# A change to a kernel

A Trainium2 kernel in Tile. Each change is traced through the code before it is run; then its result is given, and at the end why.

## The inputs

From the reference program:

~~~python
D_MODEL = 1024
BATCH = 1
SEQ = 256
DEPTH = 2
N_META = 16
CHUNK = 128
PAD = CHUNK
ROPE_THETA = 10000.0
EPS = 1e-6
LB_FLOOR = 1e-30
RET_HEADS = 4
RET_DK = 128
RET_DV = 256
HG_HEADS = 8
HG_DK = 128
HG_DV = 128
DA_HEADS = 8
DA_DH = 64
DA_DV = 2 * DA_DH
N_BRANCH = 3
BRANCH_WIDTH = 1024
D_FF = 2816
CONV_W = 3
Q_BLOCK = 128
MASK_VALUE = -1e30
RET_QK_W = RET_HEADS * RET_DK
RET_V_W = RET_HEADS * RET_DV
HG_K_W = HG_HEADS * HG_DK
HG_V_W = HG_HEADS * HG_DV
DA_QK_W = DA_HEADS * 2 * DA_DH
DA_V_W = DA_HEADS * DA_DV
IN_SPLITS = (RET_QK_W, RET_QK_W, RET_V_W, RET_V_W, HG_K_W, HG_K_W, HG_V_W, HG_V_W, DA_QK_W, DA_QK_W, DA_V_W, N_BRANCH * D_MODEL)
IN_WIDTH = sum(IN_SPLITS)
F32 = jnp.float32
kernel_name = 'hybrid_retention_hgrn2_diffattn_block'
_drawn_inputs = setup_inputs
def setup_inputs(seed: int = 0) -> dict:
    key = jax.random.key(seed)
    ks = jax.random.split(key, 16)
    def nrm(k, shape, scale):
        return jax.random.normal(k, shape, F32) * scale
    return {
        'x': nrm(ks[0], (BATCH, SEQ, D_MODEL), 1.0),
        'meta': nrm(ks[1], (N_META, D_MODEL), 1.0),
        'norm_mix_g': 1.0 + nrm(ks[2], (DEPTH, D_MODEL), 0.02),
        'w_in': nrm(ks[3], (DEPTH, D_MODEL, IN_WIDTH), D_MODEL ** -0.5),
        'w_branch': nrm(ks[4], (DEPTH, N_BRANCH, BRANCH_WIDTH, D_MODEL), BRANCH_WIDTH ** -0.5),
        'w_out': nrm(ks[5], (DEPTH, D_MODEL, D_MODEL), D_MODEL ** -0.5),
        'hg_lb': nrm(ks[6], (DEPTH, HG_K_W), 0.1),
        'da_lambda': nrm(ks[7], (DEPTH, 4, DA_DH), 0.1),
        'da_subln_g': 1.0 + nrm(ks[8], (DEPTH, DA_DV), 0.02),
        'norm_ffn_g': 1.0 + nrm(ks[9], (DEPTH, D_MODEL), 0.02),
        'w_ffn_in': nrm(ks[10], (DEPTH, D_MODEL, 2 * D_FF), D_MODEL ** -0.5),
        'ffn_conv_w': nrm(ks[11], (DEPTH, CONV_W, 2 * D_FF), CONV_W ** -0.5),
        'ffn_conv_b': nrm(ks[12], (DEPTH, 2 * D_FF), 0.01),
        'w_ffn_out': nrm(ks[13], (DEPTH, D_FF, D_MODEL), D_FF ** -0.5),
        'norm_final_g': 1.0 + nrm(ks[14], (D_MODEL,), 0.02),
    }
def setup_inputs(seed=0):
    import zlib
    import numpy as np
    out = dict(_drawn_inputs(seed))
    spreads = {}
    factors = {'da_subln_g': 4.753,
     'norm_ffn_g': 2.723,
     'ffn_conv_b': 5.683,
     'norm_final_g': 8.311,
     'hg_lb': 8.0}
    for name, (base, spread) in spreads.items():
        noise = np.random.default_rng([zlib.crc32(name.encode()), seed]).standard_normal(out[name].shape)
        drawn = base * np.exp(spread * noise) if base else spread * noise
        out[name] = __import__('jax').numpy.asarray(drawn.astype(out[name].dtype))
    for name, factor in factors.items():
        out[name] = (out[name] * factor).astype(out[name].dtype)
    return out
~~~

## The kernel

This version passes the check below. Parts that the changes do not touch are left out, as marked.

~~~python
import bisect
import heapq
import math
from contextlib import ExitStack
import numpy as np
import concourse.bass as bass
import concourse.tile as tile
from concourse import mybir
F32 = mybir.dt.float32
F32R = mybir.dt.float32r
U8 = mybir.dt.uint8
AF = mybir.ActivationFunctionType
ALU = mybir.AluOpType
PSUM = bass.MemoryType.PSUM
ADD, SUB, MUL = ALU.add, ALU.subtract, ALU.mult
P = 128
DEPTH = 2
META = 16
SEQ = 256
T = META + SEQ
D = 1024
KD = D // P
FF = 2816
FK = FF // P
EPS = 1e-6
THETA = 10000.0
RET_HEADS, RET_DK = 4, 128
DA_DH = 64
MASKED = -1e30
LEVELS = (64, 32, 16, 8, 4, 2, 1)
TAIL = T - 2 * P
BANK = 512
CHUNK_TILES = 8
SLOTS = 14
LEAD = 6.0
MARGIN = 12.0
EARLY = 12.0
DEFER = 4
WARM = 11
MARKS = "+!*"
LATE = 3
BASE = {"rq": 0, "rk": 4, "rv": 8, "rg": 16, "hq": 24, "hf": 32, "hi": 40, "hg": 48,
        "dq": 56, "dk": 64, "dv": 72, "m0": 80, "m1": 88, "m2": 96}
def _pairs(name, lo, hi):
    return [(name, j) for j in range(lo, hi)]
ORDER = (
# ... lines 47 to 68 left out
def _ktiles(name):
    return FK if name == "fo" else KD
# ... lines 71 to 88 left out
STREAM = sum(2 * _ktiles(n) for n, _ in ORDER if n[0] not in MARKS)
def _rope_perm(d):
    out = []
    for q in range(d // 32):
        out += list(range(16 * q, 16 * q + 16))
        out += list(range(d // 2 + 16 * q, d // 2 + 16 * q + 16))
    return np.array(out)
def _columns(name, tile_):
    c = np.arange(tile_ * P, (tile_ + 1) * P)
    if name in ("rq", "rk"):
        return c[_rope_perm(128)]
    if name in ("dq", "dk"):
        p = _rope_perm(64)
        return c[np.concatenate([p, 64 + p])]
    return c
# ... lines 104 to 106 left out
        tiles = sum(_turns(li), [])
# ... lines 108 to 122 left out
def _rope_tables(d, reps):
    f = np.float32
    inv = f(THETA) ** (-np.arange(0, d, 2, dtype=f) / f(d))
    ang = np.arange(T, dtype=f)[None, :] * inv[:, None].astype(f)
    cos, sin = np.cos(ang).astype(f), np.sin(ang).astype(f)
    perm = _rope_perm(d)
    c = np.concatenate([cos, cos])[perm]
    s = np.concatenate([-sin, sin])[perm]
    return np.tile(c, (reps, 1)), np.tile(s, (reps, 1))
C_COS_R, C_SIN_R, C_COS_D, C_SIN_D, C_MASK, C_IDENT, C_OWN, C_DECT, C_FIRST, C_SUM, C_MAP, C_END = \
    np.cumsum([0, T, T, T, T, T, P, P, P, 4 * META, 4 * META, 2]).tolist()
def _constants():
# ... lines 135 to 142 left out
    def decay(keys, queries):
        gap = (queries[None, :] - keys[:, None]).astype(f)
        d = np.exp(lg[None, :, None] * np.maximum(gap, 0)[:, None, :]) * f(RET_DK ** -0.5)
        return np.where(gap[:, None, :] >= 0, d, 0).astype(f)
# ... lines 147 to 150 left out
        rows = slice(i * TAIL, (i + 1) * TAIL)
        c[rows, C_DECT + i * TAIL : C_DECT + (i + 1) * TAIL] = inside[:, i % RET_HEADS]
    hd, m, q = k[:, None] // (2 * META), k[:, None] // META % 2, k[:, None] % META
    to, key = k[None, : 4 * META] // META, k[None, : 4 * META] % META
# ... lines 155 to 157 left out
    def level(s, keys, queries):
        q, key = np.arange(queries)[None, :], np.arange(keys)[:, None]
        return ((key // (2 * s) == q // s) & (key % (2 * s) < s)).astype(f)
    def odd(keys, queries):
        return (np.arange(keys)[:, None] == 2 * np.arange(queries)[None, :] + 1).astype(f)
    def even(keys, queries):
        return (np.arange(keys)[:, None] == np.arange(queries)[None, :] // 2 * 2).astype(f)
    lev = np.zeros((P, 2 * 64 + 192), f)
    block = [level(s, 32, 16) for s in LEVELS[2:6]] + [odd(32, 16), even(32, 32)]
    lev[:, :112] = np.tile(np.concatenate(block, axis=1), (4, 1))
# ... lines 168 to 170 left out
S_GM, S_GF, S_LB, S_SUB, S_CW, S_CB, S_LAM, S_END = np.cumsum(
    [0, DEPTH * KD, DEPTH * KD, DEPTH * 8, DEPTH, DEPTH * 3 * 2 * FK, DEPTH * 2 * FK,
     DEPTH * 4 * DA_DH]).tolist()
def _small(norm_mix_g, norm_ffn_g, hg_lb, da_subln_g, ffn_conv_w, ffn_conv_b,
           da_lambda):
    def feat(a):
        a = a.reshape(-1, a.shape[-1] // P, P)
        return a.transpose(2, 0, 1).reshape(P, -1)
    parts = [feat(norm_mix_g), feat(norm_ffn_g), feat(hg_lb), feat(da_subln_g),
             feat(ffn_conv_w), feat(ffn_conv_b),
             np.broadcast_to(da_lambda.reshape(1, -1), (P, da_lambda.size))]
    return np.ascontiguousarray(np.concatenate(parts, axis=1))
def _layout(x, meta, norm_mix_g, w_in, w_branch, w_out, hg_lb, da_lambda, da_subln_g,
            norm_ffn_g, w_ffn_in, ffn_conv_w, ffn_conv_b, w_ffn_out, norm_final_g):
    h = np.concatenate([meta, x[0]], axis=0).T.reshape(KD, P, T).transpose(1, 0, 2)
    c, dec, lev = _constants()
    return {
        "h": np.ascontiguousarray(h).reshape(P, KD * T),
        "w": _stream(w_in, w_branch, w_out, w_ffn_in, w_ffn_out),
        "small": _small(norm_mix_g, norm_ffn_g, hg_lb, da_subln_g, ffn_conv_w,
                        ffn_conv_b, da_lambda),
        "const": c, "dec": dec, "lev": lev,
        "gl": np.ascontiguousarray(np.broadcast_to(norm_final_g.reshape(1, D), (P, D))),
    }
class _Op:
    __slots__ = ("engine", "run", "cost", "key", "func", "tiles", "need", "after", "ready")
    def __init__(self, engine, run, cost, key, func):
        self.engine, self.run, self.cost, self.key, self.func = engine, run, cost, key, func
        self.tiles, self.need, self.after, self.ready = set(), 0, [], 0.0
class _Plan:
    CROSS = 0.4
    FREE = 0.5
    SWITCH = 1.3
    SETS = {AF.Exp: "le", AF.Ln: "le", AF.Silu: "silu", AF.Sigmoid: "sigmoid"}
    def __init__(self, tc):
        self.tc, self.nc = tc, tc.nc
        self.ops, self.seen, self.tag, self.room = [], {}, {}, {}
        self.key = 0.0
        self.group = None
        self.psum = set()
        self.main = []
    def tile(self, pool, shape, dtype, tag, bufs, name):
        t = pool.tile(shape, dtype, tag=tag, name=name, bufs=bufs)
        n = t.tensor.name
        self.seen[n] = []
        if tag in ("main", "bank", "acc"):
            self.psum.add(n)
        self.tag[n] = tag
        self.room[tag] = bufs
        return t
    def _span(self, ap):
        step = ap.ap[0][0]
        lo = ap.offset % step
        hi = lo + 1 + sum((n - 1) * abs(s) for s, n in ap.ap[1:])
        if ap.tensor.name in self.psum:
            lo, hi = lo // BANK * BANK, -(-hi // BANK) * BANK
        return ap.tensor.name, lo, hi
    def add(self, engine, run, cost, outs, ins, func=None):
        op = _Op(engine, run, cost, self.key, func)
        deps = set()
        for aps, write in ((ins, False), (outs, True)):
            for ap in aps:
                n, lo, hi = self._span(ap)
                if n not in self.seen:
                    continue
                op.tiles.add(n)
                keep = []
                for e in self.seen[n]:
                    if e[0] < hi and lo < e[1] and (write or e[3]):
                        deps.add(e[2])
                        if write and lo <= e[0] and e[1] <= hi:
                            continue
                    keep.append(e)
                keep.append((lo, hi, op, write))
                self.seen[n] = keep
        deps.discard(op)
        op.need = len(deps)
        for d in deps:
            d.after.append(op)
        self.ops.append(op)
        if self.group is not None:
            self.group.append(op)
        return op
    def hold(self, *tiles):
        for t in tiles:
            self.ops[-1].tiles.add(t.tensor.name)
    def queue(self, first, last):
        first.need += 1
        last.after.append(first)
    def in_turn(self, ops):
        taken, last = {}, {}
        for op in ops:
            for n in sorted(op.tiles):
                tag = self.tag[n]
                if n in taken:
                    self.queue(op, taken[n])
                    continue
                taken[n] = op
                if last.get(tag, op) is not op:
                    self.queue(op, last[tag])
                last[tag] = op
    def spread(self, ops, a, b):
        total = sum(o.cost + 0.25 for o in ops)
        at = 0.0
        for o in ops:
            o.key = a + (b - a) * at / total
            at += o.cost + 0.25
    def order(self):
        times, mains = [m.key for m in self.main], set(self.main)
        for op in self.ops:
            i = bisect.bisect_right(times, op.key - EARLY) - 1
            if i >= 0 and op not in mains:
                self.queue(op, self.main[i])
        left = {}
        for op in self.ops:
            for n in op.tiles:
                left[n] = left.get(n, 0) + 1
        free = {tag: [0.0] * k for tag, k in self.room.items()}
        held, out = set(), []
        engines = {"pe": 0.0, "act": 0.0, "dve": 0.0, "pool": 0.0, "sp": 0.0}
        later = {e: [] for e in engines}
        now = {e: [] for e in engines}
        count = 0
        tables = "le"
        def push(op):
            nonlocal count
            count += 1
            heapq.heappush(later[op.engine], (op.ready, count, op))
# ... lines 299 to 301 left out
        def start(op, t):
            want = {}
            for n in op.tiles:
                if n not in held:
                    want[self.tag[n]] = want.get(self.tag[n], 0) + 1
            for tag, k in want.items():
                if len(free[tag]) < k:
                    return None
                t = max(t, sorted(free[tag])[k - 1])
            return t
        def rank(op):
            late = 8.0 if op.func in self.SETS and self.SETS[op.func] != tables else 0.0
            return op.key + late
        self.end = engines
        self.busy = {e: 0.0 for e in engines}
        todo = len(self.ops)
        while len(out) < todo:
            best = None
            for e, t0 in engines.items():
                while later[e] and later[e][0][0] <= t0:
                    _, c, op = heapq.heappop(later[e])
                    now[e].append((c, op))
                found = None
                for c, op in now[e]:
                    t = start(op, t0)
                    if t is not None and (found is None or (t, rank(op), c) < found[:3]):
                        found = (t, rank(op), c, op)
                if later[e]:
                    t1 = later[e][0][0]
                    if found is None or t1 < found[0]:
                        found = (t1, 0.0, -1, None)
                if found is not None and (best is None or found[0] < best[0]):
                    best = found + (e,)
            if best is None:
                raise RuntimeError("no order: " + str([(e, [o.tiles for _, o in now[e]][:4]) for e in now]))
            t, _, c, op, e = best
            if op is None:
                engines[e] = t
                continue
            now[e].remove((c, op))
            cost = op.cost
            if op.func in self.SETS and self.SETS[op.func] != tables:
                tables = self.SETS[op.func]
                cost += self.SWITCH
                if tables == "le":
                    out.append(None)
                    todo += 1
            for n in op.tiles:
                if n not in held:
                    held.add(n)
                    f = free[self.tag[n]]
                    f.remove(min(f))
            engines[e] = t + cost
            self.busy[e] += cost
            done = t + cost + (2.0 if e == "sp" else 0.0)
            for n in op.tiles:
                left[n] -= 1
                if left[n] == 0:
                    free[self.tag[n]].append(done + self.FREE)
            for o in op.after:
                o.need -= 1
                o.ready = max(o.ready, done + (self.CROSS if o.engine != e else 0.0))
                if o.need == 0:
                    push(o)
            if op.run is not None:
                out.append(op)
            else:
                todo -= 1
        return out
    def issue(self):
        order = [None] + self.order()
        with self.tc.manual_schedule():
            for op in order:
                if op is None:
                    self.nc.scalar.preload_act_table_set("natural_log_exp_and_others")
                else:
                    op.run()
class _Engine:
    def __init__(self, plan, engine, name, fixed, each):
        self.plan, self.engine, self.name, self.fixed, self.each = plan, engine, name, fixed, each
    def __getattr__(self, method):
        f = getattr(self.engine, method)
        def call(*args, **kw):
            aps = [(k, x) for k, x in list(enumerate(args)) + list(kw.items()) if isinstance(x, bass.AP)]
            outs = [x for k, x in aps if k in (0, "out", "accum_out")]
            ins = [x for k, x in aps if k not in (0, "out", "accum_out")]
            n = math.prod(outs[0].shape[1:])
            cost = self.fixed + self.each * n
            if self.name == "act":
                cost += 0.093 * (len(aps) - 2) - (0.043 if ins[0].tensor.name in self.plan.psum else 0.0)
            elif self.name == "pool" and method != "memset":
                cost += 1.6e-3 * n
            if method == "reciprocal":
                cost += 7 * self.each * n
            elif method == "tensor_tensor_scan":
                cost += self.each * n
            elif method == "transpose":
                cost = 0.11
            elif method == "matmul" and args[1].dtype == F32R:
                cost = max(0.107, n / 2400 + 0.003)
            elif method == "matmul":
                cost = max(0.214 if args[1].shape[-1] > 32 else 0.07, 4 * n / 2400)
            elif method == "dma_start":
                cost = self.fixed + self.each * n * outs[0].shape[0]
            self.plan.add(self.name, lambda: f(*args, **kw), cost, outs, ins, args[2] if method == "activation" else None)
        return call
class _Weights:
    def __init__(self, plan, pool, w, act, dve, sp):
        self.plan, self.pool, self.w = plan, pool, w
        self.act, self.dve, self.sp = act, dve, sp
        self.used = 0
    def next(self):
        c, i = divmod(self.used, CHUNK_TILES)
        self.used += 1
        if i == 0:
            due = self.plan.key
            shape = [P, CHUNK_TILES * P]
            raw = self.plan.tile(self.pool, shape, F32, "wraw", 3, f"wraw{c}")
            hi = self.plan.tile(self.pool, shape, F32R, "whi", 4, f"whi{c}")
            lo = self.plan.tile(self.pool, shape, F32R, "wlo", 4, f"wlo{c}")
            self.plan.key = due - LEAD
            pieces = 1 if c > 1 else 2
            for p in range(pieces):
                n = CHUNK_TILES * P // pieces
                cols = slice(p * n, (p + 1) * n)
                self.sp.dma_start(raw[:, cols], self.w[c][:, cols])
                self.act.activation(hi[:, cols], raw[:, cols], AF.Copy)
                self.dve.tensor_tensor(out=lo[:, cols], in0=raw[:, cols], in1=hi[:, cols].bitcast(F32), op=SUB)
            self.plan.key = due
            self.cut = hi, lo
        hi, lo = self.cut
        return hi[:, i * P : (i + 1) * P], lo[:, i * P : (i + 1) * P]
    def chunk(self):
        for _ in range(CHUNK_TILES):
            self.next()
        return self.cut
def build(tc, a, depth=DEPTH, probe=None):
    with ExitStack() as ctx:
        plan = _Plan(tc)
        _trace(ctx, tc, plan, a, depth, probe or {})
        plan.issue()
    return plan
def _trace(ctx, tc, plan, a, depth, probe):
    nc = tc.nc
    act = _Engine(plan, nc.scalar, "act", 0.094, 0.833e-3)
    dve = _Engine(plan, nc.vector, "dve", 0.068, 1.042e-3)
    pe = _Engine(plan, nc.tensor, "pe", 0.0, 4 / 2400)
    pool = _Engine(plan, nc.gpsimd, "pool", 0.04, 0.85e-3)
    sync = _Engine(plan, nc.sync, "sp", 0.06, 4 / 360e3)
    act_queue = _Engine(plan, nc.scalar, "act", 0.06, 0.0)
    cp = ctx.enter_context(tc.tile_pool(name="cp", bufs=1))
    wp = ctx.enter_context(tc.tile_pool(name="wp", bufs=3))
    sp = ctx.enter_context(tc.tile_pool(name="sp", bufs=SLOTS))
    gp = ctx.enter_context(tc.tile_pool(name="gp", bufs=3))
    tp = ctx.enter_context(tc.tile_pool(name="tp", bufs=2))
    mp = ctx.enter_context(tc.tile_pool(name="mp", bufs=2, space=PSUM))
    bp = ctx.enter_context(tc.tile_pool(name="bp", bufs=2, space=PSUM))
    weights = _Weights(plan, wp, a["w"], act, dve, sync)
    serial = [0]
    def new(pool_, shape, dt, tag, bufs, name):
        serial[0] += 1
        return plan.tile(pool_, shape, dt, tag, bufs, f"{name}_{serial[0]}")
    def fixed(shape, name, dt=F32):
        return new(cp, shape, dt, name, 1, name)
    def slot(name, dt=F32):
        return new(sp, [P, 4 * T], dt, "slot", SLOTS, name)
    def slot4(name, dt=F32):
        return slot(name, dt).rearrange("p (a t) -> p a t", a=4)
    def gate_tile(name):
        return new(gp, [P, KD, T], F32, "gate", 3, name)
    def temp(cols, tag, bufs=2):
        return new(tp, [P, cols], F32, tag, bufs, tag)
    def temp2(tag, bufs=2):
        return temp(2 * T, tag, bufs).rearrange("p (a t) -> p a t", a=2)
    def bank(name):
        return new(bp, [P, 512], F32, "bank", 2, name)
    def acc_bank(name):
        return new(bp, [P, 512], F32, "acc", 2, name)
    def tt(out, x, y, op):
        dve.tensor_tensor(out=out, in0=x, in1=y, op=op)
    def stt(out, x, s, y, op0, op1):
        dve.scalar_tensor_tensor(out=out, in0=x, scalar=s, in1=y, op0=op0, op1=op1)
    def ts(out, x, s1, s2, op0, op1=ALU.bypass):
        dve.tensor_scalar(out=out, in0=x, scalar1=s1, scalar2=s2, op0=op0, op1=op1)
    def pair(t, n=2):
        return t.unsqueeze(1).to_broadcast([t.shape[0], n, t.shape[1]])
    def note(name, t):
        if name in probe:
            sync.dma_start(probe[name], t)
    small = fixed([P, S_END], "small")
    fixed([P, KD], "pad")
    plan.key = -10.0
# ... lines 494 to 496 left out
        plan.key = -9.0 if k == 0 else 1.4 * k - 7.0
        sync.dma_start(h[:, k : k + 2, :].rearrange("p a t -> p (a t)"), a["h"][:, k * T : (k + 2) * T])
    plan.key = 7.0 + EARLY
    sync.dma_start(small[:, S_LB:], a["small"][:, S_LB:])
    plan.key = 12.0 + EARLY
    const = fixed([P, C_END], "const")
    sync.dma_start(const, a["const"])
    ident = const[:, C_IDENT : C_IDENT + P]
    masks = fixed([P, 5 * 64], "masks", U8)
    lev = masks[:, : 2 * 64]
# ... lines 507 to 509 left out
    plan.key = 18.0 + EARLY
    dve.tensor_copy(masks, lev_f)
    plan.key = -5.0
    def ones(value, name):
        t = fixed([P, P], name)
        pool.memset(t, value)
        return t
    def ones_round(value, name):
        t = fixed([P, P], name, F32R)
        f = slot("ones")[:, :P]
        pool.memset(f, value)
        act.activation(t, f, AF.Copy)
        return t
    ones_d = ones(1.0 / D, "ones_d")
    plan.key = -9.5
    warm = bank("warm")
    for _ in range(WARM):
        pe.matmul(warm[:, :P], ones_d, ones_d, start=True, stop=True)
    plan.key = -5.0
# ... lines 529 to 531 left out
    pool.memset(eps, EPS)
    xs = [[fixed([P, KD // 2, T], f"x{n}{i}", F32R) for n in "hl"] for i in range(3)]
    def x_tile(k, folded):
        return tuple(t[:, k % 4, :] for t in xs[1 if k >= 4 else 2 if folded else 0])
    rstd = fixed([P, T], "rstd")
    lbp, keep, floor = (fixed([P, DEPTH, 8], n) for n in ("lbp", "keep", "floor"))
    nlam, subg, fmap = (fixed([P, DEPTH], n) for n in ("nlam", "subg", "fmap"))
    def lambda_init(li):
        return 0.8 - 0.6 * math.exp(-0.3 * li)
    def parameters():
# ... lines 542 to 547 left out
        tt(sm, e[:, 0], e[:, 1], ADD)
        dve.reciprocal(sm, sm)
        tt(e, e, pair(sm), MUL)
        tt(lbp[:, 0], e[:, 0], e[:, 0], SUB)
# ... lines 552 to 558 left out
        tt(pr, lp[:, :, 0, :], lp[:, :, 1, :], MUL)
        dve.tensor_reduce(out=sl, in_=pr, axis=mybir.AxisListType.X, op=ADD)
        act.activation(sl, sl, AF.Exp)
        for li in range(DEPTH):
            one = slice(li, li + 1)
            tt(nlam[:, one], sl[:, 2 * li + 1 : 2 * li + 2], sl[:, 2 * li : 2 * li + 1], SUB)
            ts(nlam[:, one], nlam[:, one], -lambda_init(li), None, ADD)
            ts(fmap[:, one], nlam[:, one], const[:, C_MAP + 1 : C_MAP + 2], const[:, C_MAP : C_MAP + 1], MUL, ADD)
            ts(subg[:, one], small[:, S_SUB + li : S_SUB + li + 1], 1.0 - lambda_init(li), None, MUL)
    def rsqrt(out, ms):
        lg = temp(T, "lnms")[:, : ms.shape[1]]
        act.activation(lg, ms, AF.Ln, bias=eps)
        act.activation(out, lg, AF.Exp, scale=-0.5)
    class Norm:
        def __init__(self, g, first=0, adds=dve):
            self.g, self.first, self.adds = g, first, adds
            self.acc = temp2("sum", 1)[:, :, first:]
            self.rest = None
            self.folded = False
            self.pairs = 0
        def take(self, ks):
            for k in ks:
                hi, lo = x_tile(k, False)
                act.activation(hi, h[:, k, :], AF.Identity, scale=self.g[:, k : k + 1])
                stt(lo, h[:, k, :], self.g[:, k : k + 1], hi.bitcast(F32), MUL, SUB)
        def square(self, ks):
            x = h[:, ks[0] : ks[-1] + 1, self.first :]
            if ks[0] == 0:
                act.activation(self.acc, x, AF.Square)
                return
            sq = temp2("two_c", 1)[:, : len(ks), self.first :]
            act.activation(sq, x, AF.Square)
            if ks[-1] == KD - 1 and len(ks) == 1:
                self.rest = sq[:, 0, :]
            else:
                acc = self.acc[:, : len(ks), :]
                self.adds.tensor_tensor(out=acc, in0=acc, in1=sq, op=ADD)
        def mean(self):
            tt(self.acc[:, 0, :], self.acc[:, 0, :], self.acc[:, 1, :], ADD)
            self.ps = bank("ms")[:, self.first : T]
            pe.matmul(self.ps, ones_d, self.acc[:, 0, :], start=True, stop=self.rest is None)
        def finish(self):
            if self.rest is None:
                self.mean()
            else:
                pe.matmul(self.ps, ones_d, self.rest, start=False, stop=True)
            rsqrt(rstd[:, self.first :], self.ps)
        def next(self):
            self.pairs += 1
            if self.pairs != DEFER + 1:
                return
            self.folded = True
            ys = []
            for k in range(KD):
                plan.key = clock[0] - 12.0 + 0.3 * k
                if k % 4 == 0:
                    ys.append(slot4("y"))
                y = ys[-1][:, k % 4, :]
                pool.tensor_tensor(out=y, in0=h[:, k, :], in1=rstd, op=MUL)
                plan.key = clock[0] - 6.0 + 0.7 * k
                hi, lo = x_tile(k, True)
                act.activation(hi, y, AF.Identity, scale=self.g[:, k : k + 1])
                stt(lo, y, self.g[:, k : k + 1], hi.bitcast(F32), MUL, SUB)
    def le_set():
        silus = [op for op in plan.ops if op.func == AF.Silu]
        op = plan.add("act", None, 0.0, [], [], AF.Ln)
        for before in silus:
            plan.queue(op, before)
    clock = [0.0]
    ahead = []
    def products(xs, name, j, t0=0):
        if name in BASE or name == "fi":
            norm.next()
        if ahead:
            return ahead.pop()
        tiles = turns.pop(0)
        main = lambda: new(mp, [P, 2, 512], F32, "main", 2, "main")[:, :, t0:T]
        ps = {i: main() for i in sorted({x[1] for x in tiles})}
        to = {x: ps[x[0]][:, x[1], :] for x in {x[1::2] for x in tiles}}
        if (name, j) == ("fo", 3):
            to[j, 1] = main()[:, 1, :]
        cost = 3 * ((T - t0) / 2400 + 0.003)
        nk = _ktiles(name)
        for _, i, k, f in tiles:
            hi, lo = (x[:, t0:] for x in xs(k))
            plan.key = clock[0]
            wh, wl = weights.next()
            def run(o=to[i, f], wh=wh, wl=wl, hi=hi, lo=lo, first=k == 0, last=k == nk - 1):
                nc.tensor.matmul(o, wh, hi, start=first, stop=False)
                nc.tensor.matmul(o, wh, lo, start=False, stop=False)
                nc.tensor.matmul(o, wl, hi, start=False, stop=last)
            plan.main.append(plan.add("pe", run, cost, [to[i, f]], [wh, wl, hi, lo]))
            clock[0] += cost
        plan.key = clock[0] - 1.0
        if (name, j) == ("fo", 3):
            return [to[j, f] for f in range(2)]
        ahead.extend(ps[i] for i in ps if i != j)
        return ps[j]
    def evacuate(out, ps):
        factor = pair(rstd[:, T - ps.shape[2] :])
        if norm.folded:
            act.activation(out, ps, AF.Copy)
        elif norm.adds is pool and norm.pairs == 1:
            act.activation(out, ps, AF.Copy)
            plan.key += 2.0
            pool.tensor_tensor(out=out, in0=out, in1=factor, op=MUL)
        else:
            tt(out, ps, factor, MUL)
    def rotate(out, ps, table):
        t0 = T - ps.shape[2]
        sh = temp2("two_c", 1)[:, :, t0:]
        dve.stream_shuffle(sh, ps, mask=[(i + 16) % 32 for i in range(32)])
        tt(out, ps, pair(const[:, 2 * table * T + t0 : (2 * table + 1) * T]), MUL)
        tt(sh, sh, pair(const[:, (2 * table + 1) * T + t0 : (2 * table + 2) * T]), MUL)
        tt(out, out, sh, ADD)
    def split(hi, lo, x):
        act.activation(hi, x, AF.Copy)
        tt(lo, x, hi.bitcast(F32), SUB)
    def to_tokens(src, vt, e):
        pt = bank("vt").rearrange("p (f c e) -> p f c e", f=2, c=2)
        for f in range(2):
            for c in range(2):
                pe.transpose(pt[:, f, c, :], src[:, f, c * P : (c + 1) * P], ident)
        for f in range(2):
            act.activation(vt[:, :, e + f * P : e + (f + 1) * P], pt[:, f], AF.Copy)
    def tail_tokens(tails):
        pm = bank("vm")
        pe.transpose(pm[:, :P], tails, ident)
        vs = temp(P, "vs", 4)
        act.activation(vs, pm[:, :P], AF.Copy)
        return vs
    def mean(ones_, sq):
        n = sq.shape[1]
        hi = new(tp, [P, T], F32R, "hsh", 2, "hsh")[:, :n]
        lo = new(tp, [P, T], F32R, "hsl", 1, "hsl")[:, :n]
        act.activation(hi, sq, AF.Copy)
        dve.tensor_tensor(out=lo, in0=sq, in1=hi.bitcast(F32), op=SUB)
        ms = bank("ms")[:, :n]
        pe.matmul(ms, ones_, hi, start=True, stop=False)
        pe.matmul(ms, ones_, lo, start=False, stop=True)
        return ms
    def split_blocks(name, blocks, t0):
        his, los = [], []
        for x in blocks:
            hi, lo = slot4(name + "hi", F32R), slot4(name + "lo", F32R)
            split(hi[:, :, t0:], lo[:, :, t0:], x[:, :, t0:])
            his.append(hi)
            los.append(lo)
        return lambda k: (his[k // 4][:, k % 4, :], los[k // 4][:, k % 4, :])
    for li in range(depth):
        last = li == depth - 1
        turns = _turns(li)
        t0 = META - 2 if last else 0
        if li == 0:
            norm = Norm(small[:, S_GM : S_GM + KD], adds=pool)
            for k in range(KD):
                plan.key = 1.4 * k - 4.0
                norm.take([k])
            for j in range(4):
                plan.key = 1.0 + 2.5 * j
                norm.square([2 * j, 2 * j + 1])
            norm.finish()
            plan.key = 13.0 + EARLY
            parameters()
        st = {}
        def ret_tail():
            q, k = (st[n][:, :, 2 * P :].unsqueeze(1).to_broadcast([P, 2, 4, TAIL]) for n in ("rq", "rk"))
            ks = temp(P, "tw")
            twice = lambda t: t.rearrange("p (e h t) -> p e h t", e=2, h=4)
            pool.tensor_copy(twice(ks), k)
            s1 = bank("s1")[:, :P]
            pe.matmul(twice(s1), ks, q, start=True, stop=True)
            w = temp(P, "tw")
# ... lines 732 to 734 left out
            st["ro"] = temp(P, "tw")
            act.activation(st["ro"], o, AF.Copy)
        def ret_head(hd):
            q, k, vt, gate = st["rq"], st["rk"], st["rvt"], st["rg"]
            if hd == 0:
                st["dec"] = slot4("dec")
                sync.dma_start(st["dec"].rearrange("p h t -> p (h t)"), a["dec"])
            dec = st["dec"][:, hd, :]
            s1 = bank("s1")
            a1 = temp(T + P + TAIL, "wts")
            parts = ((0, t0, t0, dec[:, t0:]), (P, P, T, dec[:, : P + TAIL]))
# ... lines 746 to 748 left out
            for _, q0, at, by in parts:
                tt(a1[:, at : at + T - q0], s1[:, at : at + T - q0], by, MUL)
            os = [acc_bank("ro") for _ in range(2)]
            sq = temp2("sum", 1)
            for e in range(2):
                o = os[e]
                ec = slice((hd * 2 + e) % 4 * P, (hd * 2 + e) % 4 * P + P)
                v = vt[(hd * 2 + e) // 4]
                pe.matmul(o[:, t0:T], v[:, 0, ec], a1[:, t0:T], start=True, stop=False)
                pe.matmul(o[:, P:T], v[:, 1, ec], a1[:, T : T + P + TAIL], start=False, stop=True)
            for e in range(2):
                i = (e * 4 + hd) * TAIL
                tt(os[e][:, 2 * P : T], os[e][:, 2 * P : T], st["ro"][:, i : i + TAIL], ADD)
            for e in range(2):
                act.activation(sq[:, e, t0:], os[e][:, t0:T], AF.Square)
            tt(sq[:, 0, t0:], sq[:, 0, t0:], sq[:, 1, t0:], ADD)
            r = temp(T, "hr")
            rsqrt(r[:, t0:], mean(ones_r, sq[:, 0, t0:]))
            for e in range(2):
                g = gate[:, hd * 2 + e, t0:]
                y = temp(T, "ho")[:, t0:]
                tt(y, os[e][:, t0:T], r[:, t0:], MUL)
                tt(g, y, g, MUL)
        def hg_heads(b):
# ... lines 773 to 779 left out
            at = slot4("at")
            tail = slice(2 * P, T)
            kt = temp(4 * 4 * TAIL, "kt", 1).rearrange("p (l h t) -> p l h t", l=4, h=4)
            qt = temp(12 * TAIL, "qt", 1)
# ... lines 784 to 791 left out
            def halves(t, s, end=2 * P):
                return t[:, :, :end].rearrange("p h (n two s) -> p h n two s", two=2, s=s)
            def right(t, s):
                return halves(t, s, t.shape[2])[:, :, :, 1, :]
            def fill(out, mask, x):
                s = out.shape[3]
                mask = mask.rearrange("p (n s) -> p n s", s=s).unsqueeze(1).to_broadcast([P, 8, 16 // s, s])
                dve.copy_predicated(out, mask, x.rearrange("p g (n s) -> p g n s", s=s))
            def blocks(calls, out, *moving):
                def run():
                    for o, keys, x in calls:
                        nc.tensor.matmul(o, keys, x, start=True, stop=True)
                plan.add("pe", run, 0.02 * len(calls) + 0.3, [out], [k, *moving])
            def quarters(out, moving, x):
                return blocks([(out[32 * t : 32 * t + 32, 2 * hd + c], k[:, hd, c * P + 32 * t : c * P + 32 * t + 32], x(hd, c, t))
                               for hd in hs for c in range(2) for t in range(4)], out, moving)
            extra = slot("extra")
            odd = extra[:, : 8 * P].rearrange("p (h c t) -> p h c t", h=4, c=2)
            act.activation(qt2[:, :, 8:], right(q[:, :, tail], 1)[:, :, :, 0], AF.Copy)
            act.activation(odd[:, :, :, 64:], q[:, :, : 2 * P].rearrange("p h (c n two) -> p h c n two", c=2, two=2)[:, :, :, :, 1], AF.Copy)
            tt(right(q, 1), right(q, 1), right(total, 1), MUL)
            room, at0 = slot("tot"), 0
            for i, s in reversed(list(enumerate(LEVELS))):
                pl = bank("lev")
                wide = pl[:, :256].rearrange("p (g t) -> p g t", g=8)
                some = pl[:, :128].rearrange("p (g t) -> p g t", g=8)
                tokens = lambda c, t: slice(c * P + 32 * t, c * P + 32 * t + 32)
                if s == 1:
                    quarters(wide, q, lambda hd, c, t: q[:, hd, tokens(c, t)])
                    dve.copy_predicated(near, lev[:, 80:112].unsqueeze(1).to_broadcast([P, 8, 32]), wide)
                elif s == 2:
                    act.activation(odd[:, :, :, :64].rearrange("p h c (n s) -> p h c n s", s=2),
                                   q[:, :, : 2 * P].rearrange("p h (c n two s) -> p h c n two s", c=2, two=2, s=2)[:, :, :, :, 1, :], AF.Copy)
                    quarters(wide.rearrange("p g (two t) -> p g two t", two=2), odd,
                             lambda hd, c, t: odd[:, hd, c, :].rearrange("p (two t) -> p two t", two=2)[:, :, 16 * t : 16 * t + 16])
# ... lines 827 to 831 left out
                elif s == 32:
                    for t in range(4):
                        here = slice(32 * t, 32 * t + 32)
                        act.activation(at[here, :, : 2 * P].rearrange("p h (c t) -> p h c t", c=2)[:, :, :, here],
                                       near[here].rearrange("p (h c) t -> p h c t", c=2), AF.Copy)
                    far = some.rearrange("p (h two) t -> p h (two t)", two=2)
                    blocks([(far[64 * n + 32 * c : 64 * n + 32 * c + 32, hd], k[:, hd, c * P + 64 * n : c * P + 64 * n + 32],
                             q[:, hd, c * P + 64 * n + 32 : c * P + 64 * n + 64]) for hd in hs for n in range(2) for c in range(2)], far, q)
                    for n in range(2):
                        for c in range(2):
                            x = far[64 * n + 32 * c : 64 * n + 32 * c + 32]
                            to = at[64 * n : 64 * n + 32, :, c * P + 64 * n + 32 : c * P + 64 * n + 64]
                            if c:
                                act.activation(to, x, AF.Copy)
                            else:
                                dve.tensor_copy(to, x)
                else:
                    last_q = extra[:, : 4 * TAIL].rearrange("p (h t) -> p h t", h=4)
# ... lines 850 to 858 left out
                    blocks(calls, far, q, last_q)
                    dve.tensor_copy(at[:64, :, 64:P], far[:64, :, :64])
                    act.activation(at[:64, :, P + 64 : T], far[64:, :, :80], AF.Copy)
                    act.activation(at[64:, :, tail], far[64:, :, 80:], AF.Copy)
                if s <= 8:
                    act.activation(kt[:, 6 - i, :, :], k[:, :, tail], AF.Copy)
                    if s == 1:
                        act.activation(qt1, q[:, :, tail], AF.Copy)
                    else:
                        to = {2: qt2[:, :, :8], 4: qt4, 8: qt8}[s]
                        act.activation(to.rearrange("p h (n s) -> p h n s", s=s), right(q[:, :, tail], s), AF.Copy)
                end = 2 * P if s > 8 else T
                n = end // (2 * s)
                both = total[:, :, : 2 * n].rearrange("p h (n two) -> p h n two", two=2)
                first = both[:, :, :, 0:1]
                if s == 1:
                    qr = q.rearrange("p h (n two) -> p h n two", two=2)
                    tt(qr, qr, first.to_broadcast([P, 4, n, 2]), MUL)
                else:
                    qr = halves(q, s, end)[:, :, :, 1, :]
                    tt(qr, qr, first.to_broadcast([P, 4, n, s]), MUL)
                kl = halves(k, s, end)[:, :, :, 0, :]
                tt(kl, kl, both[:, :, :, 1:2].to_broadcast([P, 4, n, s]), MUL)
                total = room[:, at0 : at0 + 4 * n].rearrange("p (h n) -> p h n", h=4)
                at0 += 4 * n
                tt(total.unsqueeze(3), first, both[:, :, :, 1:2], MUL)
            pm = acc_bank("pm")
            for i, cols in enumerate((slice(0, 128), slice(128, 192))):
                pe.matmul(pm[:, cols], kt[:, 2 * i : 2 * i + 2].rearrange("p l h t -> p (l h t)"), qt[:, cols], start=True, stop=True)
            dve.copy_predicated(am[:64], inner[:, :64], pm[:64, :64])
            low = pm[64:, 64:128].rearrange("p (h t) -> p h t", h=4)
            for s, c, x in ((2, 64, low[:, :, :8]), (1, 96, low[:, :, 8:]), (4, 128, pm[:64, 128:160]), (8, 160, pm[64:, 160:192])):
# ... lines 891 to 893 left out
                lm = inner[:, c : c + 32].rearrange("p (h t) -> p h t", h=4)
                dve.copy_predicated(right(amh, s), split_q(lm), split_q(x))
            tt(q[:, :, tail], q[:, :, tail], total[:, :, 1:2].to_broadcast([P, 4, TAIL]), MUL)
            ax = temp(4 * (P + TAIL), "ax", 1).rearrange("p (h t) -> p h t", h=4)
            for g in range(2):
                px = bank("px")[:, : 2 * (P + TAIL)].rearrange("p (h t) -> p h t", h=2)
                for j in range(2):
                    pe.matmul(px[:, j, :], k[:, 2 * g + j, :P], q[:, 2 * g + j, P:], start=True, stop=True)
                act.activation(ax[:, 2 * g : 2 * g + 2, :], px, AF.Copy)
            return lambda: hg_outputs(b, am, at, ax)
        def hg_outputs(b, am, at, ax):
            vt = st[f"hvt{b}"]
            pt = bank("ht")[:, : 4 * TAIL]
            pe.matmul(pt, st[f"hvs{b}"], am, start=True, stop=True)
            inside = temp(4 * TAIL, "am", 3)
            act.activation(inside, pt, AF.Copy)
            for hd in range(4):
                g = st["hg"][:, 4 * b + hd, t0:]
                o = acc_bank("ho")
                ec = slice(hd * P, hd * P + P)
                pe.matmul(o[:, t0:P], vt[:, 0, ec], at[:, hd, t0:P], start=True, stop=False)
                pe.matmul(o[:, P:T], vt[:, 0, ec], ax[:, hd, :], start=False, stop=False)
                pe.matmul(o[:, P:T], vt[:, 1, ec], at[:, hd, P:], start=False, stop=True)
                tt(o[:, 2 * P : T], o[:, 2 * P : T], inside[:, hd * TAIL : (hd + 1) * TAIL], ADD)
                sq = temp(T, "hsq")
# ... lines 919 to 924 left out
        def da_first(b):
# ... lines 926 to 931 left out
            for m in range(2):
                half = slice(64 * m, 64 * m + 64)
                act.activation(qs.rearrange("p (h m q) -> p h m q", h=4, m=2)[half, :, m, :], q[half, :, :META], AF.Copy)
            pool.memset(w, 0.0)
            s = bank("ds")
            pe.matmul(s[:, : 4 * META].rearrange("p (h k) -> p h k", h=4), qs, k[:, :, :META], start=True, stop=True)
            dve.tensor_tensor_reduce(out=p, in0=s[:, : 4 * META], in1=const[:, C_FIRST:C_SUM], scale=1.0,
                                     scalar=-3e38, op0=ADD, op1=ALU.max, accum_out=nm)
            ts(nm, nm, -scale, None, MUL)
            act.activation(p, p, AF.Exp, bias=nm, scale=scale, accum_out=sm)
            dve.reciprocal(cf, sm)
            tt(cf, cf, fmap[:, li : li + 1], MUL)
            dve.tensor_reduce(out=w[:, :META], in_=p.rearrange("p (h k) -> p k h", h=4), axis=mybir.AxisListType.X, op=ADD)
            ts(w[:, :META], w[:, :META], cf, None, MUL)
            wt = bank("wt")
            pe.matmul(wt[:, : 4 * META], w, const[:, C_SUM:C_MAP], start=True, stop=True)
            st[f"dw{b}"] = temp(4 * META, "am", 3)
            act.activation(st[f"dw{b}"], wt[:, : 4 * META], AF.Copy)
            st[f"dt{b}"], st[f"do{b}"] = (temp(P, n, 1).rearrange("p (g h t) -> p g h t", g=2, h=4) for n in ("dt", "dot"))
        def da_head(b, hd):
            q, k, vt, out = st[f"dq{b}"], st[f"dk{b}"], st[f"dvt{b}"], st[f"da{b}"]
            scale = DA_DH ** -0.5
            a1 = temp(T + P + TAIL, "wts")
            pool.tensor_copy(a1[:, :META], st[f"dw{b}"][:, hd * META : (hd + 1) * META])
            tiles = ((META + P, T, 0), (META, META + P, T))
            sb = [temp(2 * T, tag) for tag in ("two_a", "two_b")]
            ss = [bank("ds") for _ in range(2)]
            red = temp(12, "dm")
            nm, sm, cf = (red[:, 4 * i : 4 * i + 4].rearrange("p (t m) -> p t m", m=2) for i in range(3))
            def scores():
                for q0, nk, at in tiles:
                    for m in range(2):
                        half = slice(64 * m, 64 * m + 64)
                        nc.tensor.matmul(ss[m][:, at : at + nk], q[half, hd, q0 : q0 + P], k[half, hd, :nk], start=True, stop=True)
            plan.add("pe", scores, 0.95, [x[:, : T + P + META] for x in ss], [q[:, hd, :], k[:, hd, :]])
            plan.hold(*sb, a1)
            for i, (q0, nk, at) in enumerate(tiles):
                mask = const[:, C_MASK + T - nk : C_MASK + T]
                for m in range(2):
                    cols = slice(at, at + nk)
                    dve.tensor_tensor_reduce(out=sb[m][:, cols], in0=ss[m][:, cols], in1=mask, scale=1.0,
                                             scalar=-3e38, op0=ADD, op1=ALU.max, accum_out=nm[:, i, m : m + 1])
            ts(nm, nm, -scale, None, MUL)
            for i, (q0, nk, at) in enumerate(tiles):
                for m in range(2):
                    p = sb[m][:, at : at + nk]
                    act.activation(p, p, AF.Exp, bias=nm[:, i, m : m + 1], scale=scale, accum_out=sm[:, i, m : m + 1])
            dve.reciprocal(cf, sm)
            tt(cf[:, :, 1], cf[:, :, 1], nlam[:, li : li + 1].to_broadcast([P, 2]), MUL)
            for i, (q0, nk, at) in enumerate(tiles):
                p0, p1 = (x[:, at : at + nk] for x in sb)
                ts(p1, p1, cf[:, i, 1:2], None, MUL)
                stt(p0, p0, cf[:, i, 0:1], p1, MUL, ADD)
            w = sb[0]
            wt = bank("wt")
            pe.transpose(wt[:, :P], w[:, :P], ident)
            pe.transpose(wt[:, P : 2 * P], w[:, P : 2 * P], ident)
            pe.transpose(wt[:, 2 * P : 3 * P], w[:, T : T + P], ident)
            act.activation(a1[:, META + P : T + P], wt[:, : 2 * P], AF.Copy)
            act.activation(a1[:, META : META + P], wt[:, 2 * P : 3 * P], AF.Copy)
            for g, c in ((0, 2 * P), (1, T + P)):
                pool.tensor_copy(st[f"dt{b}"][:, g, hd, :], w[:, c : c + TAIL])
            o = acc_bank("do")
            ec = slice(hd * P, hd * P + P)
            pe.matmul(o[:, t0:T], vt[:, 0, ec], a1[:, t0:T], start=True, stop=False)
            pe.matmul(o[:, P + META : T], vt[:, 1, ec], a1[:, T : T + P], start=False, stop=True)
            for g, c in ((0, 2 * P), (1, P)):
                act.activation(st[f"do{b}"][:, g, hd, :], o[:, c : c + TAIL], AF.Copy)
            sub_norm(out[:, hd, t0 : 2 * P], o[:, t0 : 2 * P])
        def sub_norm(out, o):
            n = o.shape[1]
            sq = temp(T, "hsq")[:, :n]
            act.activation(sq, o, AF.Square)
            r = temp(T, "hr")[:, :n]
            rsqrt(r, mean(ones_h, sq))
            stt(out, o, subg[:, li : li + 1], r, MUL, MUL)
        def da_tail(b):
            o, out = st[f"do{b}"].rearrange("p g h t -> p (g h t)"), st[f"da{b}"]
            wt = bank("wt")
            pe.transpose(wt[:, :P], st[f"dt{b}"].rearrange("p g h t -> p (g h t)"), ident)
            w = temp(P, "tw")
            blocks = lambda t: t.rearrange("p (h t) -> p h t", t=TAIL)
# ... lines 1014 to 1022 left out
        def behind(f, until, apart=1):
            plan.group = ops = []
            rest = f()
            plan.group = None
            plan.in_turn(ops)
            mine = chains.setdefault(until[:2], [])
            mine.append(ops)
            if len(mine) > apart:
                plan.queue(ops[0], mine[-1 - apart][-1])
            jobs.append((until, clock[0], ops))
            return rest
        def settle(name):
            mine = [x for x in jobs if x[0] == name]
            jobs[:] = [x for x in jobs if x[0] != name]
            n = len(mine)
            for i, (_, begin, ops) in enumerate(mine):
                begin = max(begin, mine[0][1])
                span = clock[0] - MARGIN - begin
                step = span / (n + 1)
                plan.spread(ops, begin + i * step, begin + (i + 2) * step if n > 1 else begin + span)
        def block(name):
            if name not in st:
                st[name] = slot4(name)
            return st[name]
        def values(ps, vt, e):
            src = temp2("vsrc")
            evacuate(src, ps)
            plan.key += 2.0
            to_tokens(src, vt, e)
            return src
        def final():
            turns.pop(0)
            le_set()
            hi, lo = st["ghi"], st["glo"]
            accs = [[acc_bank("fo") for _ in range(2)], [bank("fo") for _ in range(2)]]
            plan.key = clock[0] - 6.0
            gain = gate_tile("gain").rearrange("p k t -> p (k t)")[:, :D]
            sync.dma_start(gain, a["gl"])
            y = gate_tile("y").rearrange("p k t -> p (k t)")[:, : 2 * D].rearrange("p (t d) -> p t d", t=2)
            sq = gate_tile("sq").rearrange("p k t -> p (k t)")[:, : 2 * D].rearrange("p (t d) -> p t d", t=2)
            tokens = lambda t: slice(META + t * P, META + (t + 1) * P)
            plan.key = clock[0] - 1.0
            for t in range(2):
# ... lines 1066 to 1073 left out
            for k, t, c in order:
# ... lines 1075 to 1080 left out
                o = accs[t][c]
                def run(o=o, wh=wh, wl=wl, gh=gh, gl=gl, end=k == FK - 1):
                    nc.tensor.matmul(o, gh, wh, start=False, stop=False)
                    nc.tensor.matmul(o, gl, wh, start=False, stop=False)
                    nc.tensor.matmul(o, gh, wl, start=False, stop=end)
# ... lines 1086 to 1261 left out
def kernel(**inputs):
# ... lines 1263 to 1267 left out
    for name, v in arrays.items():
        feed[f"in_{name}"] = v
        args[name] = nc.dram_tensor(f"in_{name}", v.shape, mybir.dt.from_np(v.dtype), kind="ExternalInput").ap()
    args["out"] = nc.dram_tensor("out", (P, 2 * D), F32, kind="ExternalOutput").ap()
# ... lines 1272 to 1277 left out
~~~

## The check

Each version is built for the chip and then run in the instruction-level simulator with its race detector on. The run must end, and the outputs must be finite and agree with the reference within bounds. A version can fail by a data race, a semaphore race, a deadlock, NaN or inf, wrong values, a read of memory that it has not written, or a refusal by the build. The simulator fills memory that was never written with NaN and refuses most reads of bytes that still belong to an earlier tile. Tile gives a tile its slot at its first write; tiles of one tag take their slots in the order in which the code first writes them, while other ready work may be reordered; a deadlock over slots is found when the kernel is built.

## Change 1, to the kernel above

~~~diff
--- before.py
+++ after.py
@@ -639,16 +639,31 @@
             to[j, 1] = main()[:, 1, :]
         cost = 3 * ((T - t0) / 2400 + 0.003)
         nk = _ktiles(name)
-        for _, i, k, f in tiles:
-            hi, lo = (x[:, t0:] for x in xs(k))
-            plan.key = clock[0]
-            wh, wl = weights.next()
-            def run(o=to[i, f], wh=wh, wl=wl, hi=hi, lo=lo, first=k == 0, last=k == nk - 1):
-                nc.tensor.matmul(o, wh, hi, start=first, stop=False)
-                nc.tensor.matmul(o, wh, lo, start=False, stop=False)
-                nc.tensor.matmul(o, wl, hi, start=False, stop=last)
-            plan.main.append(plan.add("pe", run, cost, [to[i, f]], [wh, wl, hi, lo]))
-            clock[0] += cost
+        if (name, j) == ("fo", 3):
+            for _, i, k, f in tiles:
+                hi, lo = (x[:, t0:] for x in xs(k))
+                plan.key = clock[0]
+                wh, wl = weights.next()
+                def run(o=to[i, f], wh=wh, wl=wl, hi=hi, lo=lo, first=k == 0, last=k == nk - 1):
+                    nc.tensor.matmul(o, wh, hi, start=first, stop=False)
+                    nc.tensor.matmul(o, wh, lo, start=False, stop=False)
+                    nc.tensor.matmul(o, wl, hi, start=False, stop=last)
+                plan.main.append(plan.add("pe", run, cost, [to[i, f]], [wh, wl, hi, lo]))
+                clock[0] += cost
+        else:
+            for _, i, k, _ in tiles[::2]:
+                hi, lo = (x[:, t0:] for x in xs(k))
+                plan.key = clock[0]
+                ws = [weights.next() for _ in range(2)]
+                def run(os=[to[i, f] for f in range(2)], ws=ws, hi=hi, lo=lo, first=k == 0, last=k == nk - 1):
+                    for n, (w, x) in enumerate(((0, hi), (0, lo), (1, hi))):
+                        for turn in range(2):
+                            for row in range(2):
+                                f = (row + turn) % 2
+                                rows = slice(64 * row, 64 * row + 64)
+                                nc.tensor.matmul(os[f], ws[f][w][rows], x[rows], start=first and n + turn == 0, stop=last and n == 2 and turn == 1)
+                plan.main.append(plan.add("pe", run, 2 * cost, [to[i, f] for f in range(2)], [*ws[0], *ws[1], hi, lo]))
+                clock[0] += 2 * cost
         plan.key = clock[0] - 1.0
         if (name, j) == ("fo", 3):
             return [to[j, f] for f in range(2)]
~~~

### Trace

1. The diff has one hunk, in `products`.
 - The old loop survives unchanged under `if (name, j) == ("fo", 3):`.
 - Every other product takes the `else` loop. It walks `tiles[::2]`, draws two weight tiles per trip, and makes one planned operation of twelve matmuls.
 - Each matmul contracts 64 partitions, `rows = slice(64 * row, 64 * row + 64)`, into `os[0]` or `os[1]`.
 - Buffers touched: tag `main` (PSUM), `whi` and `wlo`, and the split activations. `clock[0]` advances by `2 * cost`. No tag, pool or tile shape changes.

2. Where do `os[0]` and `os[1]` lie? `main` makes `new(mp, [P, 2, 512], F32, "main", 2, "main")[:, :, t0:T]`. One index of the middle axis is 512 fp32 values, 2 KiB, which is one bank. `to` maps (i, f) to `ps[x[0]][:, x[1], :]`, so f = 0 is one bank and f = 1 the next. The free size is T − t0, 272 in layer 0 and 258 in the last layer, within 512. Each matmul stays in one bank.

3. Does the pairing survive? The old loop drew one weight tile per tile; the new one draws two per pair, taking i and k from the even entry and f from 0 and 1. This holds if `tiles` lists f = 0 then f = 1 for each (i, k). `_turns` is left out, so its order cannot be checked; the verdict does not rest on it. The count fits the line `STREAM = sum(2 * _ktiles(n) ...)`, two weight tiles per k.

4. Can two `weights.next()` calls straddle a chunk? `CHUNK_TILES` is 8. From an even count, draws 0,1 then 2,3 up to 6,7 stay in one chunk. From an odd count a pair could straddle, but `whi` and `wlo` have 4 buffers, and `plan.add` is given `[*ws[0], *ws[1], hi, lo]`, so both chunks are dependencies. No read precedes its writer.

5. Are the sums right? Unroll for k = 0, n = 0:
 - turn 0, row 0: f = 0, rows 0–63, start true, bank 0.
 - turn 0, row 1: f = 1, rows 64–127, start true, bank 1.
 - turn 1, row 0: f = (0+1)%2 = 1, rows 0–63, start false, bank 1.
 - turn 1, row 1: f = (1+1)%2 = 0, rows 64–127, start false, bank 0.
 So each bank gets one start and then the other half of K. The three `n` passes use (0, hi), (0, lo), (1, hi): hi·hi, hi·lo, lo·hi, as before.

6. A middle trip, say k = 4, has `first` false, hence no start, and all twelve matmuls accumulate. In the last trip, k = 7 (21 for `fo`), n = 2 and turn = 1 give stop on both banks. Each bank has one start and one stop, and the start clears only its own bank. In program order the values equal the old ones up to summation order.

7. Are the operands legal? `ws[f][w][rows]` is a [64, 128] slice at partition 0 or 64, and `x[rows]` starts at the same partition. Both are F32R in SBUF and the output starts at PSUM partition 0. The printed `scores` also contracts 64-row halves at starts 0 and 64, though in fp32. The Trainium skill's TensorE page (Matmul & The Clock Gate) takes the row position from the operands' start partition, at 0/32/64/96. So row 0 and row 1 are two different row tiles of the array.

8. Is the closure safe? `os`, `ws`, `hi`, `lo`, `first` and `last` are bound as defaults. `f`, `rows`, `n` and `turn` are locals of `run`. No late binding goes wrong.

9. Does the planner deadlock? The operation holds one `main` tile and the weight chunks, as two old operations did. `plan.main` gets fewer entries with rising keys, and `order` queues work behind a main only at `op.key - EARLY`. The rest of `order` is partly left out. Nothing printed makes a cycle.

10. Now the order between adjacent matmuls. What separates turn 0, row 1 (bank 1) from turn 1, row 0 (bank 1)? They stand next to each other on the TensorE queue, come from different row tiles, and write the same bank and all four quadrants. The Trainium skill's PSUM page says that different row tiles cannot access one bank at the same time and that software must synchronise them. It reports a collision error for two such writes at four or more columns; these write 258 or 272.

11. Could queue order close this? Row tiles at different row groups run concurrently, with starts about 4 ns apart. Take a stream of about 113 ns (272 / 2.4). Row 0's first matmul starts at 0, row 1's at about 4. Row 0 is free at about 113 and may begin on bank 1, while row 1 still streams into bank 1 until about 117. In-order completion does not stop that overlap.

12. Does the same occur across `n`? At the end of n = 0 stands turn 1, row 1 into bank 0. Then comes n = 1, turn 0, row 0 into bank 0. Again different row tiles and one bank, with nothing between. Per operation there are three crossings inside `n` and two between them, repeated for every k of every product.

13. Does the framework insert a wait? All twelve run inside one `op.run()`, and the plan orders whole operations only. The automatic tracking gives two TensorE instructions queue order alone, and that is stated to be enough except across row tiles, where the advice is to give each row tile its own PSUM tile. Here both row tiles share both banks. No semaphore lies between them.

14. Compare `scores` in `da_head`: m = 0 uses rows 0–63 into `ss[0]` and m = 1 uses rows 64–127 into `ss[1]`, for both query tiles. There a bank only ever sees one row tile within the operation. The new code alternates banks per `turn`, which keeps the two matmuls of one turn apart but not the neighbours across turns.

15. Weighing: sums, flags, slots and legality hold as far as printed, with `_turns` unseen. The fault met first is in the first product, at its first k: the third matmul follows the second into the same bank from another row tile, unordered. The forecast is a PSUM bank conflict reported as a data race. The remaining doubt is whether the detector models row tiles as concurrent; if it takes TensorE as strictly serial, the values come out right.

Verdict before the run: it fails with a data race (chance of passing: 24 in 100).

### Result

The version failed with a data race.

~~~text
PsumBankConflict: PSUM bank conflict (core 0): PE WRITE(main_38_113) and the earlier PE WRITE(main_38_113) both use PSUM bank 1, partitions 0-31, and nothing orders them: the earlier instruction is PE instruction #13 and engine PE is only synchronized with PE instructions through #0. PSUM collision: two Tensor Engine matmuls from different row tiles (stationary operands at SBUF partitions 64 and 0, tiling mode 64x128) write the same PSUM bank quadrant (partitions 0-127 and 0-127) without ordering. The PE array runs different row tiles of one tiling mode concurrently; on trn2 this is NRT error 1004 (PSUM_COLLISION) at 4 or more fp32 columns per matmul and silently wrong sums at 1-2 columns.
Prior Instruction I-2452 :  PE Matmult out=[dt.float32@main_38_113_set+512:[[1024, 128], [1, 272]]] in=[dt.float32r@xh0_14_89_set+69632:[[1088, 64], [1, 272]], dt.float32r@whi0_116_set+65664:[[1024, 64], [1, 128]]] start_tensor_calc=True stop_tensor_calc=False tile_size=(64, 128) tile_position=(64, 0) 
Current Instruction I-2453 :  PE Matmult out=[dt.float32@main_38_113_set+512:[[1024, 128], [1, 272]]] in=[dt.float32r@xh0_14_89_set:[[1088, 64], [1, 272]], dt.float32r@whi0_116_set+128:[[1024, 64], [1, 128]]] start_tensor_calc=False stop_tensor_calc=False tile_size=(64, 128) tile_position=(0, 0) 
~~~

## Trying a fix

Step 10 found this fault. I-2452, row tile (64, 0), and I-2453, row tile (0, 0), are its turn 0, row 1 and turn 1, row 0; both write `main_38_113` at offset 512, bank 1. Step 12's crossings need the same ordering, including those between operations.

~~~diff
--- before.py
+++ after.py
@@ -490,5 +490,5 @@
             sync.dma_start(probe[name], t)
     small = fixed([P, S_END], "small")
-    fixed([P, KD], "pad")
+    fence = fixed([P, KD], "pad")
     plan.key = -10.0
     sync.dma_start(small[:, :S_LB], a["small"][:, :S_LB])
@@ -652,15 +652,19 @@
                 clock[0] += cost
         else:
+            sides = dict.fromkeys(ps, 0)
             for _, i, k, _ in tiles[::2]:
                 hi, lo = (x[:, t0:] for x in xs(k))
                 plan.key = clock[0]
                 ws = [weights.next() for _ in range(2)]
-                def run(os=[to[i, f] for f in range(2)], ws=ws, hi=hi, lo=lo, first=k == 0, last=k == nk - 1):
-                    for n, (w, x) in enumerate(((0, hi), (0, lo), (1, hi))):
-                        for turn in range(2):
+                def run(both=ps[i], side=sides[i], os=[to[i, f] for f in range(2)], ws=ws, hi=hi, lo=lo, first=k == 0, last=k == nk - 1):
+                    for turn in range(2):
+                        if turn:
+                            nc.vector.tensor_copy(fence[:, :2].unsqueeze(2), both[:, :, :1])
+                        for n, (w, x) in enumerate(((0, hi), (0, lo), (1, hi))):
                             for row in range(2):
-                                f = (row + turn) % 2
+                                f = (row + turn + side) % 2
                                 rows = slice(64 * row, 64 * row + 64)
                                 nc.tensor.matmul(os[f], ws[f][w][rows], x[rows], start=first and n + turn == 0, stop=last and n == 2 and turn == 1)
+                sides[i] = 1 - sides[i]
                 plan.main.append(plan.add("pe", run, 2 * cost, [to[i, f] for f in range(2)], [*ws[0], *ws[1], hi, lo]))
                 clock[0] += 2 * cost
~~~

Within a turn each bank sees one row tile. Before the swap, VectorE reads both banks, so tracked waits run TensorE to VectorE to TensorE. The alternating `side` makes the next operation start with the previous pairing. Each bank keeps one start and one stop. Risks are the read inside an open accumulation group, the newly written `pad` tile, and the unseen `_turns` order, where a wrong pairing would give wrong values. A pass is likelier than not. Chance of passing: 70 in 100.

The patched version stopped with an error in the simulator.

~~~text
RuntimeError: Attempt to read from psum tensor main_38_113 but that data is in the middle of an accumulation group. 
~~~

### A second try, on top of the first

The bank conflict is not reported again; the first try's fence fell short. Its `tensor_copy(fence..., both[:, :, :1])` reads `main_38_113` after the `turn` 0 matmuls of the first k. Each bank then has its start, but `stop=last and n == 2 and turn == 1` comes only in the last k's second turn, so both groups are open. The message names exactly such a read. The added copy, not the pairing by `side`, set it off. The fence must make TensorE wait on its own turn 0 without touching PSUM. Operand `hi` serves: pass n = 2, the last before the swap, reads it in both row tiles, and pass n = 0, the first after it, reads it again. Copying its first column onto itself on VectorE waits for those reads, and the next matmul waits for that write. The `fence` tile is no longer needed.

~~~diff
--- before.py
+++ after.py
@@ -490,5 +490,5 @@
             sync.dma_start(probe[name], t)
     small = fixed([P, S_END], "small")
-    fence = fixed([P, KD], "pad")
+    fixed([P, KD], "pad")
     plan.key = -10.0
     sync.dma_start(small[:, :S_LB], a["small"][:, :S_LB])
@@ -657,8 +657,8 @@
                 plan.key = clock[0]
                 ws = [weights.next() for _ in range(2)]
-                def run(both=ps[i], side=sides[i], os=[to[i, f] for f in range(2)], ws=ws, hi=hi, lo=lo, first=k == 0, last=k == nk - 1):
+                def run(side=sides[i], os=[to[i, f] for f in range(2)], ws=ws, hi=hi, lo=lo, first=k == 0, last=k == nk - 1):
                     for turn in range(2):
                         if turn:
-                            nc.vector.tensor_copy(fence[:, :2].unsqueeze(2), both[:, :, :1])
+                            nc.vector.tensor_copy(hi[:, :1], hi[:, :1].bitcast(F32))
                         for n, (w, x) in enumerate(((0, hi), (0, lo), (1, hi))):
                             for row in range(2):
~~~

The write to `hi` must wait for all turn 0 reads of that column, and the first matmul of turn 1 reads it in rows 0 to 63, so TensorE is ordered behind both row tiles. No open group is read. The column already holds rounded F32R values, so writing it again should keep them. Risks are that rounding, the unseen operands of left-out calls, and the order of `_turns`; none looks likely to fail. Chance of passing: 77 in 100.

The patched version passed the check.

The run confirms that the order suffices: the conflict and the open-group error are gone and values agree. It was not run on a chip. The patch cures the fault and keeps the paired row tiles. It gives up swapping banks within each `n` pass, and TensorE's overlap across the swap, since it waits there for VectorE. The plan does not count that copy. The alternation by `side` was not tested alone.

## Why change 1 failed

The deciding rule comes from the Trainium skill's PSUM page: different row tiles of one tiling mode may not write one PSUM bank and quadrant unordered, because the array runs them concurrently. Before the change each matmul in these lines contracted all 128 partitions, so the product had one row tile and TensorE's queue order was enough.

The first try met a second rule, this one from the simulator: data inside an open accumulation group may not be read from PSUM. The PSUM page says that hardware allows such a read when it is synchronised.

A chip would be harmed by the original fault: the page and the message give error 1004 at four or more columns.

The trace in hindsight. The forecast was right. Step 10 decided it by unrolling to two neighbouring matmuls. Steps 11 and 13 hold as well: neither queue order nor the plan closes the gap. Recounted: 3 × 2 × 2 = 12 matmuls, three same-bank crossings between neighbours inside the passes and two between them, 258 or 272 columns, 272 / 2.4 ≈ 113 ns.

Step 12 is too wide in one phrase: "every k of every product" leaves out that `("fo", 3)` keeps the old loop, as step 1 says. Step 2 is too wide in giving 258 columns for the whole last layer: `values` evacuates its product into the full-width `src`, so such a product spans 272 there too. Both widths fit one bank.

Step 3 rested on the left-out `_turns` and said so, as step 9 did for `order`. The result settles step 15's doubt: the detector does treat row tiles as concurrent. The changed version stopped at its first crossing, so the later ones of step 12 were not reached. The patched version keeps the two draws per pair, the twelve half-height matmuls and the start and stop on each bank, and its values agree. That bears out the pairing of step 3 and the sums of steps 5 and 6, in a different order of passes. It also built without a slot deadlock.

To carry over. When a change splits a contraction into row tiles that accumulate into the same banks, list the operand start partition, the bank and the output quadrants of each matmul, and look for any two, adjacent or not, with different start partitions that write one quadrant of one bank with no ordering between them beyond the queue's. An ordering added there must not read PSUM inside an open accumulation group, which the simulator refuses.
